# A change to a kernel

A Trainium2 kernel in raw Bass. Each change is traced through the code before it is run; then its result is given, and at the end why.

## The inputs

From the reference program:

~~~python
D_MODEL = 1024
BATCH = 1
SEQ = 512
DEPTH = 1
POOL_WIDTH = D_MODEL // 2
POOL_WINDOWS = (2, 4, 8, 16)
N_POOL_GROUPS = len(POOL_WINDOWS)
POOL_GROUP = POOL_WIDTH // N_POOL_GROUPS
N_HEADS = 8
HEAD_DIM = 64
ATTN_WIDTH = N_HEADS * HEAD_DIM
MOBA_BLOCK = 256
MOBA_TOPK = 3
Q_CHUNK = 32
D_FF = 4 * D_MODEL
N_BRANCHES = 2
IN_WIDTH = POOL_WIDTH + 3 * ATTN_WIDTH + N_BRANCHES * D_MODEL
EPS = 1e-6
NEG = -1e30
CHUNK = 64
D_CONV = D_MODEL
CONV_WIDTH = 31
SSM_EXPAND = 2
D_INNER = SSM_EXPAND * D_MODEL
N_SSM_HEADS = D_INNER // HEAD_DIM
D_STATE = 128
N_GROUPS = 4
SSM_CONV_WIDTH = 4
D_XBC = D_INNER + 2 * N_GROUPS * D_STATE
D_FF_2 = ((8 * D_MODEL // 3 + 255) // 256) * 256
IN_COLS = 2 * D_CONV + D_INNER + D_XBC + N_SSM_HEADS + 2 * D_MODEL
NORM_EPS = 1e-6
LN_EPS = 1e-5
_drawn_inputs = setup_inputs
def setup_inputs(seed=0):
    out = dict(first_inputs(seed))
    for name, value in second_inputs(seed + 1).items():
        if name != "x":
            out[name + "_2"] = value
    return out
def setup_inputs(seed=0):
    import zlib
    import numpy as np
    out = dict(_drawn_inputs(seed))
    spreads = {}
    factors = {'norm_mix_pre': 2.92,
     'b_gate': 8.0,
     'pool_scale': 3.743,
     'norm_mix_post': 3.606,
     'norm_mlp_pre': 4.129,
     'norm_mlp_post': 12.375,
     'b_ada_mix_2': 8.0,
     'norm_mix_w_2': 3.515,
     'conv_dw_b_2': 42.42,
     'conv_ln_w_2': 24.13,
     'conv_ln_b_2': 200.0,
     'ssm_conv_b_2': 59.146,
     'd_skip_2': 200.0,
     'ssm_norm_w_2': 18.254,
     'b_ada_ffn_2': 24.077,
     'norm_ffn_w_2': 8.0}
    for name, (base, spread) in spreads.items():
        noise = np.random.default_rng([zlib.crc32(name.encode()), seed]).standard_normal(out[name].shape)
        drawn = base * np.exp(spread * noise) if base else spread * noise
        out[name] = __import__('jax').numpy.asarray(drawn.astype(out[name].dtype))
    for name, factor in factors.items():
        out[name] = (out[name] * factor).astype(out[name].dtype)
    return out
~~~

## The kernel

This version passes the check below. Parts that the changes do not touch are left out, as marked.

~~~python
from contextlib import ExitStack
import numpy as np
import concourse.bass as bass
from concourse import mybir
F32 = mybir.dt.float32
F32R = mybir.dt.float32r
ACT = mybir.ActivationFunctionType
ALU = mybir.AluOpType
AX = mybir.AxisListType
P = 128
S = 512
D = 1024
KC = D // P
# ... lines 14 to 36 left out
P_WOUT = P_BRANCH + 4
P_MLP = P_WOUT + 4
MLP_GROUPS = 4
P_DT = P_MLP + MLP_GROUPS * 8
P_GRP = P_DT + 1
P_GATE = P_GRP + 8 * GROUPS
P_CONV = P_GATE + 2
P_GATE2 = P_CONV + 4
P_SSM = P_GATE2 + 2
P_WOUT2 = P_SSM + 8
P_FFN = P_WOUT2 + 4
P_END = P_FFN + FFN_GROUPS * (FC + 8)
T_PAIR = 0
T_BRANCH = T_PAIR + 8 * PAIRS
T_WOUT = T_BRANCH + 16
T_MLP = T_WOUT + 8
T_DT = T_MLP + MLP_GROUPS * 16
T_GRP = T_DT + 1
T_GATE = T_GRP + 16 * GROUPS
T_CONV = T_GATE + 4
T_GATE2 = T_CONV + 8
T_SSM = T_GATE2 + 4
T_WOUT2 = T_SSM + 16
T_FFN = T_WOUT2 + 8
T_END = T_FFN + FFN_GROUPS * (2 * FC + 8)
G_CONV_W, G_CONV_B = 0, 2 * CONV_TAPS
G_SSM_W = G_CONV_B + 2
G_SSM_B = G_SSM_W + 6 * SSM_TAPS
G_D = G_SSM_B + 6
GCOLS = G_D + 4
COLS = {}
def _cols():
    at = 0
    for name, n in [("norm_mix_pre", 8), ("b_gate", 16), ("pool_scale", 4), ("norm_mix_post", 8),
                    ("norm_mlp_pre", 8), ("norm_mlp_post", 8), ("b_ada", 48), ("norm_mix_w", 8),
                    ("norm_ffn_w", 8), ("final_norm_w", 8), ("conv_ln_w", 8), ("conv_ln_b", 8), ("ssm_norm_w", 16),
                    ("dt_bias", 1), ("a_log", 1), ("group", GCOLS * GROUPS)]:
        COLS[name] = at
        at += n
    return at
NCOL = _cols()
def build(nc, x_in, w_in, cols_in, poolw_in, ada_in, c_in, out):
    A_USE_SSM = 4 * KC
    A_USE_FFN = A_USE_SSM + KC
    B_USE_CONV = KC + MLP_GROUPS * KC
    B_USE_SSM = B_USE_CONV + KC
    B_USE_WOUT = B_USE_SSM + KC
    B_USE_FFN = B_USE_WOUT + KC
    with ExitStack() as ctx:
        def sb(name, shape, dt=F32):
            return ctx.enter_context(nc.sbuf_tensor(name, shape, dt))
        def sem(name):
            return ctx.enter_context(nc.semaphore(name))
        gemm_bank = [ctx.enter_context(nc.psum_tensor(f"gemm_bank{b}", [P, S], F32)) for b in range(4)]
        aux = [ctx.enter_context(nc.psum_tensor(f"aux_bank{b}", [P, S], F32)) for b in range(4)]
        raw = [sb(f"w_raw{s}", [P, PANEL]) for s in range(2)]
        whi = [sb(f"w_hi{s}", [P, PANEL], F32R) for s in range(2)]
        wlo = [sb(f"w_lo{s}", [P, PANEL], F32R) for s in range(2)]
        h = sb("h", [P, KC, S])
        a_hi = sb("a_hi", [P, KC, S], F32R)
        a_raw = sb("a_raw", [P, KC, S])
        a_lo = nc.alloc_sbuf_tensor_at("a_lo", [P, KC, S], F32R, offset=nc.sbuf_base - KC * S * 4)
        CHUNK = S * 4
        b_at = nc.sbuf_base
        scratch = sb("scratch", [P, 16, S])
        b_hi = nc.alloc_sbuf_tensor_at("b_hi", [P, KC, S], F32R, offset=b_at)
        b_lo = nc.alloc_sbuf_tensor_at("b_lo", [P, KC, S], F32R, offset=b_at + KC * CHUNK)
        b_raw = scratch[:, KC:2 * KC, :]
        arena_at = nc.sbuf_base
        arena = sb("arena", [P, 32, S])
        f_hi = nc.alloc_sbuf_tensor_at("f_hi", [P, FC, S], F32R, offset=arena_at)
        f_lo = nc.alloc_sbuf_tensor_at("f_lo", [P, FC, S], F32R, offset=arena_at + FC * CHUNK)
        ada_w = [arena[:, 8 + 3 * s:11 + 3 * s, :].rearrange("p a n -> p (a n)") for s in range(ADA_SLOTS)]
        c_row = arena[:, 30:32, :].rearrange("p a n -> p (a n)")
        conv_u = arena[:, 0:8, :]
        y_ssm = arena[:, 8:24, :]
        g_conv = arena[:, 24:32, :]
        g_ssm = arena[:, 0:8, :]
        ssm_out = arena[:, 16:24, :]
        ffn_t = [arena[:, 22 + s, :] for s in range(2)]
        ffn_raw = [arena[:, 24 + s, :] for s in range(2)]
        x_dt = scratch[:, 2:6, :]
        state = scratch[:, 6:9, :]
        cb = scratch[:, 9, :]
        b_t = scratch[:, 10, :]
        c_t = scratch[:, 11, :]
        b_n = sb("b_n", [P, S])[:, :]
        e_row = [scratch[:, 0, :], scratch[:, 1, :], b_t, b_n]
        ln_sq = scratch[:, 0:8, :]
        u_buf = scratch[:, 12:14, :]
        gates = arena[:, 0:16, :]
        y = arena[:, 0:8, :]
        pool_x = arena[:, 16:20, :]
        probs = [arena[:, 20:24, :], scratch[:, 4:8, :]]
        probs_t = [arena[:, 24:28, :], scratch[:, 12:16, :]]
        y_attn = arena[:, 20:28, :]
        q_s = arena[:, 28, :]
        k_s = arena[:, 29, :]
        v_s = arena[:, 30, :]
        v_n = arena[:, 31, :]
        win = [arena[:, 28, :], arena[:, 29, :]]
        tmp = sb("tmp", [P, 2, S])
        acc31 = sb("acc31", [P, 2, S])
        sq_acc = acc31[:, 0, :]
        first_sq = arena[:, 0:8, :]
        seg_pair = scratch[:, 14:16, :]
        ln_sum = b_n
        x_win = [seg_pair[:, 0, :], seg_pair[:, 1, :], state[:, 2, :]]
        dt_x = scratch[0:SSM_HEADS, 4, :]
        dt_e, dt_s, dt_q = [scratch[:, 2, c * P:(c + 1) * P] for c in range(3)]
        dt_r, dt_p = [aux[3][:, c * P:(c + 1) * P] for c in range(1, 3)]
        da_t = scratch[:, 3, 0:P]
        cum = sb("cum", [SSM_HEADS, S])
        cum_t = sb("cum_t", [P, QT * SSM_HEADS])
        dt_t = sb("dt_t", [P, QT * SSM_HEADS])
        win_t = sb("win_t", [P, QT * SSM_HEADS])
        dec_t = sb("dec_t", [P, QT * SSM_HEADS])
        cum_at = nc.sbuf_base
        cum_g, dt_g, win_g, dec_g = [sb(n, [P, QT, GH]) for n in ("cum_g", "dt_g", "win_g", "dec_g")]
        gcol = sb("gcol", [P, GCOLS])
        shift_pair = nc.alloc_sbuf_tensor_at("shift_pair", [P, 2 * KC], F32R, offset=cum_at)
        shift_row = arena[0:2, 28, 0:2 * P]
        causal = sb("causal", [P, P])
        mod_part = sb("mod_part", [P, 12])
        mod_half = sb("mod_half", [P, 1])
        mod = sb("mod", [P, 48])
        gain2 = sb("gain2", [P, 2 * KC])
        neg_exp_a = sb("neg_exp_a", [SSM_HEADS, 1])
        h_sum = sb("h_sum", [P, QT])
        new_part = sb("new_part", [P, QT])
        new_sum = aux[3][:, 0:QT]
        shift_out = new_part[:, 0:2]
        rinv2 = sb("rinv2", [P, QT])
        one_gain2 = sb("one_gain2", [P, 2])
        sq = sb("sq", [P, 2, S])
        dist_at = nc.sbuf_base
        row_b = sb("row_b", [P, 2, S])
        dist = nc.alloc_sbuf_tensor_at("dist", [P, S], F32, offset=dist_at)
        row_pair = [acc31, row_b, seg_pair]
        seg = [row_pair[hh // 2 % 3][:, hh % 2, :] for hh in range(GH)]
        cum_dram = nc.dram_tensor("cum_rows", [SSM_HEADS, S], F32, kind="Internal").ap()
        sq_sum = dist[:, :]
        y_sq = [sq[:, 0, :], sq[:, 1, :], tmp[:, 0, :], tmp[:, 1, :]]
        r_row = acc31[:, 1, :]
        cross = acc31[:, 1, :]
        cross_sum = row_b[:, 1, :]
        gained_sq = [tmp[:, 0, :], tmp[:, 1, :]]
        gained_sum = acc31[:, 0, :]
        gained_part, cross_part, sq_part = [aux[b][:, :] for b in (1, 2, 3)]
        cross_all = aux[3][:, QT:2 * QT]
        gained_all = aux[0][:, 0:2 * QT].rearrange("p (j n) -> p j n", n=2)[:, :, 1]
        squares_all = aux[0][:, 0:2 * QT].rearrange("p (j n) -> p j n", n=2)[:, :, 0]
        step3 = [tmp[:, 0, :], tmp[:, 1, :], acc31[:, 0, :]]
        pool_step = {3: arena[:, 20, :], 5: arena[:, 21, :], 7: arena[:, 22, :]}
        new_sq = [arena[:, 23 + n, :] for n in range(7)] + [aux[3][:, :]]
        first_relu = arena[:, 21, :]
        cols = sb("cols", [P, NCOL])
# ... lines 194 to 209 left out
        tile_done = sem("tile_done")
# ... lines 211 to 231 left out
        a_hi_ready = sem("a_hi_ready")
        a_lo_ready = sem("a_lo_ready")
        b_hi_ready = sem("b_hi_ready")
        b_lo_ready = sem("b_lo_ready")
# ... lines 236 to 330 left out
        ginv_ready = sem("ginv_ready")
        yop_raw = sem("yop_raw")
# ... lines 333 to 360 left out
        def _(sp):
# ... lines 362 to 379 left out
            for n, first, end in parts:
                sp.wait_ge(out_raw, KC * n + end)
                sp.dma_start(out[:, first:end, HALF[n]], a_raw[:, first:end, HALF[n]]).then_inc(out_done, 16)
# ... lines 383 to 442 left out
        def _(pe):
            def high_products(bank, slot, blocks, hi, lo, ready=None, of=slice(None)):
                for n, (blk, k) in list(enumerate(blocks))[of]:
# ... lines 446 to 448 left out
                    pe.matmul(gemm_bank[bank][:, :], whi[slot][:, w], hi[:, k, :], start=(n == 0), stop=False)
                    pe.matmul(gemm_bank[bank][:, :], whi[slot][:, w], lo[:, k, :], start=False, stop=False)
            def low_products(bank, slot, blocks, hi):
                last = len(blocks) - 1
                for n, (blk, k) in enumerate(blocks):
                    mm = pe.matmul(gemm_bank[bank][:, :], wlo[slot][:, blk * P:blk * P + P], hi[:, k, :],
                                   start=False, stop=(n == last))
                mm.then_inc(tile_done, 1)
            def tile_high(i, panel, t, p_it, t_it, blocks, hi, lo, ready=None, first=False, of=slice(None)):
# ... lines 458 to 460 left out
                high_products(t % 4, panel % 2, blocks, hi, lo, ready, of)
            def tile_low(i, panel, t, p_it, blocks, hi, first=False):
                if first:
                    pe.wait_ge(w_lo_ready, panel + p_it * i + 1)
                low_products(t % 4, panel % 2, blocks, hi)
            def tile(i, panel, t, p_it, t_it, blocks, hi, lo, ready=None, first=False):
                tile_high(i, panel, t, p_it, t_it, blocks, hi, lo, ready, first)
                tile_low(i, panel, t, p_it, blocks, hi, first)
            def tile_pair(tiles, hi, lo, hi_ready, lo_ready, low_weights_first):
                for n in range(len(tiles[0][5])):
                    pe.wait_ge(hi_ready[0], hi_ready[1] + n)
                    for i, panel, t, p_it, t_it, blocks in tiles:
# ... lines 473 to 477 left out
                        pe.matmul(gemm_bank[t % 4][:, :], whi[panel % 2][:, w], hi[:, k, :], start=(n == 0), stop=False)
                        if low_weights_first:
                            if n == 0:
                                pe.wait_ge(w_lo_ready, panel + p_it * i + 1)
                            pe.matmul(gemm_bank[t % 4][:, :], wlo[panel % 2][:, w], hi[:, k, :], start=False, stop=False)
                if not low_weights_first:
                    for i, panel, t, p_it, t_it, blocks in tiles:
                        pe.wait_ge(w_lo_ready, panel + p_it * i + 1)
                        for blk, k in blocks:
                            pe.matmul(gemm_bank[t % 4][:, :], wlo[panel % 2][:, blk * P:blk * P + P], hi[:, k, :],
                                      start=False, stop=False)
                last = len(tiles[0][5]) - 1
                for n in range(last + 1):
                    pe.wait_ge(lo_ready[0], lo_ready[1] + n)
                    for i, panel, t, p_it, t_it, blocks in tiles:
                        blk, k = blocks[n]
                        mm = pe.matmul(gemm_bank[t % 4][:, :], whi[panel % 2][:, blk * P:blk * P + P], lo[:, k, :],
# ... lines 495 to 509 left out
            def first_pair():
# ... lines 511 to 514 left out
                def highs(n):
# ... lines 516 to 519 left out
                    for k in chunks(n):
                        pe.wait_ge(a_hi_ready, k + 1)
# ... lines 522 to 553 left out
            def pair_of_heads(i, first):
# ... lines 555 to 589 left out
                def values():
                    pe.wait_ge(t_read, 9 * i + 9)
                    pe.wait_ge(b_lo_ready, i + 1)
# ... lines 593 to 615 left out
                else:
                    tile_pair([(i, 0, j, 4, 8, wide(j)) for j in range(2)], a_hi, a_lo,
                              (a_hi_ready, 1), (a_lo_ready, 1), False)
# ... lines 619 to 635 left out
            def branch_tiles(panel, t, k0):
                blocks = [[(4 * k + m, k0 + k) for k in range(4)] for m in range(4)]
                tile_pair([(0, P_BRANCH + panel, t + m, 0, 0, blocks[m]) for m in range(2)], b_hi, b_lo,
                          (b_hi_ready, k0 + 1), (b_lo_ready, k0 + 2), False)
                for m in range(2, 4):
                    tile(0, P_BRANCH + panel, t + m, 0, 0, blocks[m], b_hi, b_lo)
# ... lines 642 to 653 left out
            with pe.Fori(0, 2) as i:
                tile_pair([(i, P_WOUT, T_WOUT + j, 2, 4, wide(j)) for j in range(2)], a_hi, a_lo,
                          (a_hi_ready, KC + 1), (a_lo_ready, KC + 1), True)
# ... lines 657 to 685 left out
            def first_four():
# ... lines 687 to 690 left out
                for n, k in enumerate(NEW_ORDER):
                    pe.wait_ge(a_hi_ready, 2 * KC + n + 1)
# ... lines 693 to 721 left out
            def mlp(i, first):
                if first:
                    first_four()
                else:
                    tile_pair([(i, P_MLP, T_MLP + j, 8, 16, wide(j)) for j in range(2)], a_hi, a_lo,
                              (a_hi_ready, 2 * KC + 1), (a_lo_ready, 2 * KC + 1), True)
# ... lines 728 to 731 left out
                tile_pair([(i, P_MLP + 4, T_MLP + 8 + j, 8, 16, wide(j)) for j in range(2)], b_hi, b_lo,
                          (b_hi_ready, KC + KC * i + 1), (b_lo_ready, 1 + KC + KC * i + 1), False)
                for j in range(2, 8):
                    tile(i, P_MLP + 4 + j // 2, T_MLP + 8 + j, 8, 16, wide(j), b_hi, b_lo, first=j % 2 == 0)
# ... lines 736 to 771 left out
            def first_three():
                three = [(P_DT, T_DT, 0), (P_GRP, T_GRP, 0), (P_GRP, T_GRP + 1, 1)]
                for k in range(KC):
                    pe.wait_ge(a_hi_ready, 3 * KC + k + 1)
# ... lines 776 to 933 left out
            def full(p, t, hi, lo, hi_ready=None, lo_ready=None, low_weights_first=False):
                if hi_ready is not None:
                    tile_pair([(0, p, t + j, 0, 0, wide(j)) for j in range(2)], hi, lo, hi_ready, lo_ready,
                              low_weights_first)
                    return
                for j in range(2):
                    tile(0, p, t + j, 0, 0, wide(j), hi, lo, first=j == 0)
# ... lines 941 to 947 left out
            for m in range(4):
                full(P_CONV + m, T_CONV + 2 * m, b_hi, b_lo,
                     *((b_hi_ready, B_USE_CONV + 1), (b_lo_ready, B_USE_CONV + 2), True) if m == 0 else ())
# ... lines 951 to 959 left out
            for m in range(4):
                full(P_SSM + m, T_SSM + 2 * m, b_hi, b_lo,
                     *((b_hi_ready, B_USE_SSM + 1), (b_lo_ready, B_USE_SSM + 2), False) if m == 0 else ())
            for m in range(4):
                full(P_SSM + 4 + m, T_SSM + 8 + 2 * m, a_hi, a_lo,
                     *((a_hi_ready, A_USE_SSM + 1), (a_lo_ready, A_USE_SSM + 1), False) if m == 0 else ())
            for m in range(4):
                full(P_WOUT2 + m, T_WOUT2 + 2 * m, b_hi, b_lo,
                     *((b_hi_ready, B_USE_WOUT + 1), (b_lo_ready, B_USE_WOUT + 2), False) if m == 0 else ())
            def first_ffn_pair():
                slot = P_FFN % 2
                for k in range(KC):
                    pe.wait_ge(a_hi_ready, A_USE_FFN + k + 1)
# ... lines 973 to 1010 left out
            for grp in range(FFN_GROUPS):
                p0, t0 = P_FFN + grp * (FC + 8), T_FFN + grp * (2 * FC + 8)
                def up(i, j):
                    tile(i, p0 + j // 2, t0 + j, 2, 4, wide(j), b_hi, b_lo, first=j % 2 == 0)
                if grp == 0:
                    tile_pair([(0, p0 + 1, t0 + j, 2, 4, wide(j)) for j in (2, 3)], b_hi, b_lo,
                              (b_hi_ready, B_USE_FFN + 1), (b_lo_ready, B_USE_FFN + 2), True)
# ... lines 1018 to 1080 left out
        def _(act):
            def round_weights(i, panel, p_it, tile_t, t_it):
# ... lines 1083 to 1085 left out
                act.activation(whi[panel % 2][:, :], raw[panel % 2][:, :], ACT.Copy).then_inc(w_hi_ready, 1)
# ... lines 1087 to 1091 left out
            def roots(n, sem_, value, e=0):
                act.wait_ge(sem_, value)
# ... lines 1094 to 1103 left out
            for n in range(FIRST_PIECES):
                part = first_piece(n)
                act.wait_ge(w_part_loaded[n] if n < FIRST_PIECES - 1 else w_loaded[0], 16)
                act.activation(whi[0][:, part], raw[0][:, part], ACT.Copy) \
                    .then_inc(w_part_ready if n < FIRST_PIECES - 1 else w_hi_ready, 1)
                for k in (2 * n, 2 * n + 1):
                    act.wait_ge(x_loaded[k], 16)
                    act.activation(a_hi[:, k, :], h[:, k, :], ACT.Identity, scale=col("norm_mix_pre", k)) \
                        .then_inc(a_hi_ready, 1)
# ... lines 1113 to 1117 left out
            with act.Fori(0, PAIRS) as i:
# ... lines 1119 to 1125 left out
                def turned(n):
# ... lines 1127 to 1129 left out
                    act.activation(probs_t[head][:, j, j * P:S], bank[:, j * P:S], ACT.Copy).then_inc(t_read, 1)
# ... lines 1131 to 1135 left out
                act.activation(v_n, aux[2][:, :], ACT.Copy).then_inc(t_read, 1)
# ... lines 1137 to 1142 left out
                act.activation(chunk(b_hi, i), aux[3][:, :], ACT.Copy).then_inc(b_hi_ready, 1)
# ... lines 1144 to 1146 left out
            for m in range(KC):
# ... lines 1148 to 1151 left out
                act.activation(y_attn[:, m, :], gemm_bank[m % 4][:, :], ACT.Copy).then_inc(bank_free[m % 4], 1)
                if m % 4 == 3:
                    round_weights(0, P_BRANCH + 2 + m // 4, 0, T_BRANCH + m + 1, 0)
            for g4 in range(4):
                act.wait_ge(einsum_done, g4 + 1)
                act.activation(b_hi[:, 4 + g4, :], aux[g4][:, :], ACT.Identity, scale=col("pool_scale", g4)) \
                    .then_inc(b_hi_ready, 1)
            for m in range(KC):
                act.wait_ge(m_ready, m + 1)
                act.activation(a_hi[:, m, :], a_raw[:, m, :], ACT.Copy).then_inc(a_hi_ready, 1)
# ... lines 1162 to 1179 left out
            act.activation(r_row, aux[0][:, :], ACT.Copy).then_inc(r_copied, 1)
            for n, k in enumerate(NEW_ORDER):
                act.wait_ge(h_ready, n + 1)
                act.activation(a_hi[:, k, :], h[:, k, :], ACT.Identity, scale=col("norm_mlp_pre", k)) \
                    .then_inc(a_hi_ready, 1)
# ... lines 1185 to 1195 left out
            def mlp(i, first, last):
                for j in range(8):
# ... lines 1198 to 1200 left out
                    act.activation(b_hi[:, j, :], bank, ACT.Square).then_inc(b_hi_ready, 1)
# ... lines 1202 to 1211 left out
                for j in range(8):
# ... lines 1213 to 1225 left out
                    if last and j == KC - 1:
                        act.wait_ge(w_loaded[P_GRP % 2], 16 * (P_GRP // 2 + 1))
                        act.wait_ge(tile_done, T_DT)
                        for of, ready in ((slice(0, PANEL // 2), first_half), (slice(PANEL // 2, PANEL), w_hi_ready)):
                            act.activation(whi[P_GRP % 2][:, of], raw[P_GRP % 2][:, of], ACT.Copy).then_inc(ready, 1)
# ... lines 1231 to 1241 left out
            def operand_shifted(n, shift):
                for k in range(KC):
                    act.wait_ge(pre_raw, KC * (n - 2) + k + 1)
                    act.activation(a_hi[:, k, :], a_raw[:, k, :], ACT.Identity, bias=mod[:, shift + k:shift + k + 1]) \
                        .then_inc(a_hi_ready, 1)
# ... lines 1247 to 1265 left out
            def ssm_group(i, first, last):
# ... lines 1267 to 1300 left out
                def c4_end(n):
                    j = 4 + n
                    act.wait_ge(freed(j), free_value(T_GRP + j) + 4 * i)
                    if n < 4:
# ... lines 1305 to 1309 left out
                        act.activation(chunk(y_ssm, 4 * i + n), e_row[n % 2], ACT.Copy).then_inc(xcopy, 1)
# ... lines 1311 to 1323 left out
                act.activation(chunk(g_conv, 2 * i), src, ACT.Copy).then_inc(freed(10), 1)
                act.wait_ge(bt_done, i + 1)
                act.activation(b_n, aux[2][:, :], ACT.Copy).then_inc(bn_ready, 1)
                src = bank_of(11)
                act.activation(chunk(g_conv, 2 * i + 1), src, ACT.Copy).then_inc(freed(11), 1)
# ... lines 1329 to 1350 left out
                def z_copy(q):
                    src = bank_of(12 + q)
                    act.activation(zbuf[q], src, ACT.Copy).then_inc(freed(12 + q), 1)
# ... lines 1354 to 1368 left out
                for q in range(2):
                    act.wait_ge(u_sum_step, 2 * i + q + 1)
                    act.activation(chunk(conv_u, 2 * i + q), aux[q][:, :], ACT.Copy).then_inc(uc_ready, 1)
# ... lines 1372 to 1375 left out
                for q in range(4):
                    t = T_GRP + 12 + q
                    act.wait_ge(bank_free[t % 4], free_value(t) + 4 * i)
                    act.activation(zbuf[q], zbuf[q], ACT.Silu).then_inc(z_ready, 1)
            exp_steps()
            ssm_group(0, True, False)
            with act.Fori(1, GROUPS - 1) as i:
                ssm_group(i, False, False)
            ssm_group(GROUPS - 1, False, True)
            def after(p, t):
                round_weights(0, p + 2, 0, t + 2, 0)
            load_table(ACT.Sqrt)
            act.wait_ge(y_done, 8 * GROUPS)
            for k in range(KC):
                act.wait_ge(centered, k + 1)
                act.activation(ln_sq[:, k, :], conv_u[:, k, :], ACT.Square).then_inc(sq_ready, 1)
            after(P_GATE, T_GATE)
            roots(5, sum_done, 6, e=1)
            load_table(ACT.Silu)
            for q in range(2):
                act.wait_ge(tap[q], (CONV_TAPS - 1) * GROUPS)
            def store_gate(j):
                t = T_GATE + j
                act.wait_ge(tile_done, t + 1)
                act.activation(g_ssm[:, j, :], gemm_bank[t % 4][:, :], ACT.Copy).then_inc(bank_free[t % 4], 1)
            def silu_value(k):
                value = b_raw[:, k, :]
                act.wait_ge(b_hi_ready, B_USE_CONV + k + 1)
                act.activation(value, value, ACT.Silu, bias=col("conv_ln_b", k)).then_inc(ln_silu, 1)
            def silu_operand(k):
                act.wait_ge(ln_raw, k + 1)
                act.activation(b_hi[:, k, :], b_raw[:, k, :], ACT.Silu, bias=col("conv_ln_b", k)).then_inc(b_hi_ready, 1)
            silu_operand(0), silu_operand(1)
            store_gate(0)
            silu_operand(2), silu_operand(3)
            store_gate(1)
            for k in range(4, KC):
                silu_operand(k)
            store_gate(2)
            for k in range(5):
                silu_value(k)
            after(P_GATE + 1, T_GATE + 2)
            silu_value(5)
            store_gate(3)
            silu_value(6), silu_value(7)
            gate_values(GROUPS - 1)
            after(P_CONV, T_CONV)
            def group_squares(m):
                for k in range(4 * m, 4 * m + 4):
                    if m and k == 4 * m:
                        act.wait_ge(sq_read, m)
                    act.activation(y_sq[k % 4], y_ssm[:, k, :], ACT.Square).then_inc(sq_ready, 1)
            act.wait_ge(yz_ready, 4 * GROUPS)
            group_squares(0)
            for k in range(KC):
                act.activation(g_conv[:, k, :], g_conv[:, k, :], ACT.Sigmoid).then_inc(gc_ready, 1)
            for j in range(4):
                t = T_GATE + j
                act.wait_ge(bank_free[t % 4], free_value(t))
                act.activation(g_ssm[:, j, :], g_ssm[:, j, :], ACT.Sigmoid).then_inc(gs_ready, 1)
            def group_root(m):
                act.wait_ge(sq_read, m + 1)
                act.activation(aux[m][:, :], aux[m][:, :], ACT.Sqrt, bias=eps[:, 0:1], scale=1.0 / (4 * P)) \
                    .then_inc(groot_ready, 1)
            load_table(ACT.Sqrt)
            for m in range(4):
                if m:
                    after(P_CONV + m, T_CONV + 2 * m)
                if m < 3:
                    group_squares(m + 1)
                group_root(m)
            for m in range(2):
                for j in range(2):
                    t = T_GATE2 + 2 * m + j
                    act.wait_ge(tile_done, t + 1)
# ... lines 1451 to 1468 stand in the diff
                    act.activation(b_hi[:, k, :], b_raw[:, k, :], ACT.Copy).then_inc(b_hi_ready, 1)
                after(P_SSM + 4 + m, T_SSM + 8 + 2 * m)
            load_table(ACT.Sqrt)
            act.activation(shift_pair[:, :].rearrange("p (k n) -> p k n", n=2)[:, :, 0], mod[:, 24:24 + KC],
                           ACT.Copy).then_inc(shift_ready, 1)
            for k in range(KC):
                act.wait_ge(h_ready, 2 * KC + k + 1)
                act.wait_ge(sq_sum_step, 18 + max(k - 1, 0))
                act.activation(sq[:, k % 2, :], h[:, k, :], ACT.Square).then_inc(ysq_ready, 1)
                act.activation(a_hi[:, k, :], h[:, k, :], ACT.Identity, scale=gain2[:, KC + k:KC + k + 1]) \
                    .then_inc(a_hi_ready, 1)
                if k % 2 == 1:
                    after(P_WOUT2 + k // 2, T_WOUT2 + k - 1)
            roots(6, sum_done, 7)
            for k in range(KC):
                act.wait_ge(pre_raw, KC + k + 1)
                act.activation(b_hi[:, k, :], b_raw[:, k, :], ACT.Identity, bias=mod[:, 24 + k:24 + k + 1]) \
                    .then_inc(b_hi_ready, 1)
                if k == 0:
                    act.wait_ge(shift_done, 1)
                    act.activation(shift_row, aux[2][0:2, 0:2 * P], ACT.Copy).then_inc(shift_read, 1)
            def ffn_up(grp, i, j, p_it, t_it, n_it):
                p, t = P_FFN + grp * (FC + 8) + j, T_FFN + grp * (2 * FC + 8) + 2 * j
                n = FC * grp + j + n_it * i
                if grp or j:
                    act.wait_ge(tile_done, t + t_it * i + 1)
                    if grp or j >= 2:
                        act.wait_ge(f_lo_ready, n - 1)
                    act.activation(ffn_t[(FC * grp + j) % 2], gemm_bank[t % 4][:, :], ACT.Silu) \
                        .then_inc(bank_free[t % 4], 1)
                else:
                    round_weights(0, p + 2, 0, t + 2, 0)
                    act.wait_ge(bank_free[t % 4], free_value(t))
                    act.wait_ge(pair_scaled, 1)
                    act.activation(ffn_t[0], ffn_t[0], ACT.Silu, bias=shift_out[:, 0:1]).then_inc(pair_gate, 1)
                act.wait_ge(f_raw, n + 1)
                kk = j + n_it * i
                act.activation(chunk(f_hi, kk), ffn_raw[(FC * grp + j) % 2], ACT.Copy).then_inc(f_hi_ready, 1)
                if grp or j:
                    round_weights(i, p + 2, p_it, t + 2, t_it)
            for grp in range(FFN_GROUPS):
                ffn_up(grp, 0, 0, 0, 0, 0), ffn_up(grp, 0, 1, 0, 0, 0)
                with act.Fori(0, FC // 2 - 1) as i:
                    ffn_up(grp, i, 2, 2, 4, 2), ffn_up(grp, i, 3, 2, 4, 2)
                ffn_up(grp, 0, FC - 1, 0, 0, 0)
                p0, t0 = P_FFN + grp * (FC + 8) + FC, T_FFN + grp * (2 * FC + 8) + 2 * FC
                if grp == FFN_GROUPS - 1:
                    load_table(ACT.Sqrt)
                for k in range(KC if grp < FFN_GROUPS - 1 else KC - 1):
                    if grp == FFN_GROUPS - 1:
                        act.wait_ge(h_ready, 4 * KC + k + 1)
                        act.wait_ge(sq_sum_step, 26 + max(k - 1, 0))
                        act.activation(sq[:, k % 2, :], h[:, k, :], ACT.Square).then_inc(ysq_ready, 1)
                    if p0 + k + 2 < P_END:
                        round_weights(0, p0 + k + 2, 0, t0 + k + 1, 0)
            for n, half in enumerate(HALF):
                tiles = slice(2 * n, 2 * n + 2)
                act.wait_ge(h_ready, 5 * KC + n)
                if n == 0:
                    act.wait_ge(sq_sum_step, 32)
                act.activation(sq[:, 1, half], h[:, KC - 1, half], ACT.Square).then_inc(ysq_ready, 1)
                act.wait_ge(sum_done, 8 + n)
                act.activation(root[:, tiles], aux[0][:, tiles], ACT.Sqrt, bias=eps[:, 0:1], scale=1.0 / D) \
                    .then_inc(root_ready, 1)
        @block.vector
        def _(dve):
            def inverse(n):
                dve.wait_ge(root_ready, n + 1)
                if n:
                    dve.wait_ge(rinv_ready, n)
                dve.reciprocal((rinv2 if n == 4 else rinv)[:, :], root[:, :]).then_inc(rinv_ready, 1)
            def normed_shifted(n, q, base, part):
                inverse(n)
                dve.wait_ge(r_ready, n + 1)
                for k in range(KC):
                    dve.scalar_tensor_tensor(a_raw[:, k, :], h[:, k, :],
                                             gain2[:, KC * part + k:KC * part + k + 1], aux[1][:, :],
                                             ALU.mult, ALU.mult).then_inc(pre_raw, 1)
                for k in range(KC):
                    dve.wait_ge(a_hi_ready, base + k + 1)
                    dve.scalar_tensor_tensor(a_lo[:, k, :], a_raw[:, k, :],
                                             mod[:, 24 * part + k:24 * part + k + 1], a_hi[:, k, :].bitcast(F32),
                                             ALU.add, ALU.subtract).then_inc(a_lo_ready, 1)
            def low_parts(use, gain, chunks=range(KC)):
                for k in chunks:
                    dve.wait_ge(a_hi_ready, use + k + 1)
# ... lines 1555 to 1565 left out
            dve.sem_inc(b_lo_ready, 1)
# ... lines 1567 to 1598 left out
            with dve.Fori(0, PAIRS) as i:
# ... lines 1600 to 1638 left out
                dve.wait_ge(b_hi_ready, i + 1)
                dve.tensor_tensor(chunk(b_lo, i), aux[3][:, :], chunk(b_hi, i).bitcast(F32), ALU.subtract) \
                    .then_inc(b_lo_ready, 1)
# ... lines 1642 to 1673 left out
            for g in range(4):
                dve.wait_ge(b_hi_ready, 4 + g + 1)
                dve.scalar_tensor_tensor(b_lo[:, 4 + g, :], aux[g][:, :], col("pool_scale", g),
                                         b_hi[:, 4 + g, :].bitcast(F32), ALU.mult, ALU.subtract).then_inc(b_lo_ready, 1)
            gated_attention(KC - 1)
            dve.wait_ge(gate_ready, 2 * KC)
            for m in range(KC):
# ... lines 1681 to 1684 left out
                dve.tensor_tensor(a_raw[:, m, :], gates[:, 8 + m, :], bank, ALU.add).then_inc(m_ready, 1)
                dve.wait_ge(m_ready, m + 1)
                dve.sem_inc(bank_free[m % 4], 1)
                for k in range(max(m - 1, 0), m if m < KC - 1 else KC):
                    dve.wait_ge(a_hi_ready, KC + k + 1)
                    dve.tensor_tensor(a_lo[:, k, :], a_raw[:, k, :], a_hi[:, k, :].bitcast(F32), ALU.subtract) \
# ... lines 1691 to 1746 left out
            def mlp(i, first, last):
                for j in range(8):
# ... lines 1749 to 1751 left out
                    value = first_relu if first and j == 0 else bank
                    dve.scalar_tensor_tensor(value, bank, 0.0, r_row, ALU.max, ALU.mult).then_inc(relu_ready, 1)
# ... lines 1754 to 1760 left out
                    dve.tensor_tensor(b_lo[:, j, :], value, b_hi[:, j, :].bitcast(F32), ALU.subtract) \
                        .then_inc(b_lo_ready, 1)
                    if not (first and j == 0):
                        dve.wait_ge(b_lo_ready, 1 + KC + KC * i + j + 1)
# ... lines 1765 to 1819 left out
            def new_operand(k):
                dve.wait_ge(h_ready, KC + k + 1)
                dve.scalar_tensor_tensor(a_raw[:, k, :], h[:, k, :], gain2[:, k:k + 1], aux[2][:, :],
# ... lines 1823 to 1845 left out
            for k in range(KC):
                dve.wait_ge(a_hi_ready, 3 * KC + k + 1)
                dve.scalar_tensor_tensor(a_lo[:, k, :], a_raw[:, k, :], mod[:, k:k + 1], a_hi[:, k, :].bitcast(F32),
# ... lines 1849 to 1986 left out
                                  causal[:, :].unsqueeze(1).to_broadcast([P, QT, P]), ALU.mult).then_inc(cbm_ready, 1)
                dve.wait_ge(cbm_ready, i + 1)
                for n in range(3):
                    next_state(n)
                    if n < 2:
                        taps(2)
                for k in range(GH // 2):
                    weigh(2 * k), weigh(2 * k + 1)
                    if k:
                        skip(k - 1)
                    taps(4)
                assert next_tap == [CONV_TAPS, CONV_TAPS]
                for q in range(2):
                    dve.wait_ge(tap[q], (CONV_TAPS - 1) * (i + 1))
                for q in range(2):
                    if first and q == 0:
                        dve.tensor_copy(u_sum, aux[q][:, :]).then_inc(u_sum_step, 1)
                    else:
                        dve.wait_ge(u_sum_step, 2 * i + q)
                        dve.tensor_tensor(u_sum, u_sum, aux[q][:, :], ALU.add).then_inc(u_sum_step, 1)
                skip(3)
                if not last:
                    gated_outputs(i)
            def gated_outputs(i):
                for q in range(4):
                    dve.wait_ge(z_ready, 4 * i + q + 1)
                    dve.wait_ge(yskip, 4 * i + q + 1)
                    yk = chunk(y_ssm, 4 * i + q)
                    dve.tensor_tensor(yk, yk, [tmp[:, 0, :], tmp[:, 1, :], sq[:, 0, :], sq[:, 1, :]][q], ALU.mult) \
                        .then_inc(yz_ready, 1)
            softplus_steps()
            ssm_group(0, True, False)
            with dve.Fori(1, GROUPS - 1) as i:
                ssm_group(i, False, False)
            ssm_group(GROUPS - 1, False, True)
            dve.wait_ge(mean_spread, 1)
            for k in range(KC + 2):
                if k < KC:
                    dve.scalar_tensor_tensor(conv_u[:, k, :], aux[1][:, :], -1.0 / D, conv_u[:, k, :],
                                             ALU.mult, ALU.add).then_inc(centered, 1)
                if k >= 7:
                    dve.wait_ge(sq_ready, SQ_LN + k - 1)
                    if k == 7:
                        dve.tensor_tensor(ln_sum, ln_sq[:, 4, :], ln_sq[:, 5, :], ALU.add).then_inc(ln_sum_step, 1)
                    else:
                        dve.wait_ge(ln_sum_step, k - 7)
                        dve.tensor_tensor(ln_sum, ln_sum, ln_sq[:, k - 2, :], ALU.add).then_inc(ln_sum_step, 1)
            dve.wait_ge(ln_low_step, 3)
            dve.wait_ge(ln_sum_step, 3)
            dve.tensor_tensor(ln_sum, ln_sum, ln_sq[:, 0, :], ALU.add).then_inc(ln_sum_step, 1)
            inverse(5)
            dve.wait_ge(r_ready, 6)
            dve.wait_ge(centered, KC)
            for k in range(KC):
                dve.scalar_tensor_tensor(b_raw[:, k, :], conv_u[:, k, :], col("conv_ln_w", k), aux[1][:, :],
                                         ALU.mult, ALU.mult).then_inc(ln_raw, 1)
            for k in range(KC):
                dve.wait_ge(ln_silu, k + 1)
                dve.tensor_tensor(b_lo[:, k, :], b_raw[:, k, :], b_hi[:, k, :].bitcast(F32),
                                  ALU.subtract).then_inc(b_lo_ready, 1)
            gated_outputs(GROUPS - 1)
            def group_inverse(m):
                dve.wait_ge(groot_ready, m + 1)
                dve.reciprocal(aux[m][:, :], aux[m][:, :]).then_inc(ginv_ready, 1)
            for k in range(KC):
                t = T_CONV + k
                if k % 2 == 0:
                    for n in range(1, 4):
                        dve.wait_ge(sq_ready, 4 * KC + 2 * k + n)
                        if n > 1:
                            dve.wait_ge(group_step, 3 * (k // 2) + n - 1)
                        dve.tensor_tensor(y_sq[0], y_sq[0], y_sq[n], ALU.add).then_inc(group_step, 1)
                dve.wait_ge(gc_ready, k + 1)
                dve.wait_ge(tile_done, t + 1)
                dve.tensor_tensor(g_conv[:, k, :], g_conv[:, k, :], gemm_bank[t % 4][:, :], ALU.mult) \
# ... lines 2062 to 2081 stand in the diff
            for k in range(KC + 1):
                if k < KC:
                    t = T_SSM + 8 + k
                    t1 = T_SSM + k
                    dve.wait_ge(tile_done, t + 1)
                    dve.wait_ge(bank_free[t1 % 4], free_value(t1))
                    dve.tensor_tensor(ssm_out[:, k, :], ssm_out[:, k, :], gemm_bank[t % 4][:, :], ALU.add) \
                        .then_inc(bank_free[t % 4], 1)
                    dve.wait_ge(bank_free[t % 4], free_value(t))
                    dve.tensor_tensor(ssm_out[:, k, :], ssm_out[:, k, :], g_ssm[:, k, :], ALU.mult).then_inc(ssm_step, 1)
                    dve.wait_ge(ssm_step, k + 1)
                    dve.tensor_tensor(b_raw[:, k, :], ssm_out[:, k, :], g_conv[:, k, :], ALU.add).then_inc(merged, 1)
                if k >= 1:
                    dve.wait_ge(b_hi_ready, B_USE_WOUT + k)
                    dve.tensor_tensor(b_lo[:, k - 1, :], b_raw[:, k - 1, :], b_hi[:, k - 1, :].bitcast(F32),
                                      ALU.subtract).then_inc(b_lo_ready, 1)
            def add_gated(k, t, part, n, done_count):
                dve.wait_ge(tile_done, done_count)
                dve.wait_ge(h_ready, n - KC + 1)
                hk = chunk(h, k)
                c = 24 * part + 16 + k
                g_ = mod[:, c:c + 1] if isinstance(c, int) else mod[:, bass.ds(c, 1)]
                dve.scalar_tensor_tensor(hk, gemm_bank[t % 4][:, :], g_, hk, ALU.mult, ALU.add).then_inc(h_ready, 1)
                dve.wait_ge(h_ready, n + 1)
                dve.sem_inc(bank_free[t % 4], 1)
            def add_square(k, first, n):
                dve.wait_ge(ysq_ready, n + k + 1)
                dve.wait_ge(sq_sum_step, first + k)
                dve.tensor_tensor(sq_sum, sq_sum, sq[:, k % 2, :], ALU.add).then_inc(sq_sum_step, 1)
            dve.memset(sq_sum, 0.0).then_inc(sq_sum_step, 1)
            def plain_low(k):
                dve.wait_ge(a_hi_ready, A_USE_FFN + k + 1)
                dve.scalar_tensor_tensor(a_lo[:, k, :], h[:, k, :], gain2[:, KC + k:KC + k + 1],
                                         a_hi[:, k, :].bitcast(F32), ALU.mult, ALU.subtract).then_inc(a_lo_ready, 1)
            shift_of = shift_pair[:, :].rearrange("p (k n) -> p k n", n=2)
            dve.wait_ge(shift_ready, 1)
            dve.tensor_tensor(shift_of[:, :, 1], mod[:, 24:24 + KC], shift_of[:, :, 0].bitcast(F32),
                              ALU.subtract).then_inc(shift_ready, 1)
            for k in range(KC):
                add_gated(k, T_WOUT2 + k, 0, 2 * KC + k, T_WOUT2 + k + 1)
                if k >= 1:
                    add_square(k - 1, 18, 16)
                    plain_low(k - 1)
            dve.wait_ge(ysq_ready, 24)
            dve.wait_ge(sq_sum_step, 25)
            dve.tensor_tensor(sq_sum, sq_sum, sq[:, 1, :], ALU.add).then_inc(ffn_squares, 1)
            plain_low(KC - 1)
            dve.wait_ge(b_lo_ready, B_USE_WOUT + 1 + KC)
            dve.wait_ge(h_ready, 3 * KC)
            inverse(6)
            dve.wait_ge(r_ready, 7)
            for k in range(KC):
                dve.scalar_tensor_tensor(b_raw[:, k, :], h[:, k, :], gain2[:, KC + k:KC + k + 1], aux[1][:, :],
                                         ALU.mult, ALU.mult).then_inc(pre_raw, 1)
            for k in range(KC):
                dve.wait_ge(b_hi_ready, B_USE_FFN + k + 1)
                dve.scalar_tensor_tensor(b_lo[:, k, :], b_raw[:, k, :], mod[:, 24 + k:24 + k + 1],
                                         b_hi[:, k, :].bitcast(F32), ALU.add, ALU.subtract).then_inc(b_lo_ready, 1)
            def first_ffn_up():
                gate, value = gemm_bank[T_FFN % 4][:, :], gemm_bank[(T_FFN + 1) % 4][:, :]
                dve.wait_ge(shift_done, 2)
                dve.tensor_copy(shift_out, aux[3][:, 0:2]).then_inc(pair_scaled, 1)
                dve.wait_ge(tile_done, T_FFN + 2)
                dve.tensor_copy(ffn_t[1], aux[1][:, :]).then_inc(pair_scaled, 1)
                dve.wait_ge(pair_scaled, 2)
                dve.tensor_tensor(ffn_t[0], gate, ffn_t[1], ALU.mult).then_inc(bank_free[T_FFN % 4], 1)
                dve.tensor_tensor(value, value, ffn_t[1], ALU.mult).then_inc(pair_scaled, 1)
                dve.wait_ge(pair_scaled, 3)
                dve.wait_ge(pair_gate, 1)
                dve.scalar_tensor_tensor(ffn_raw[0], value, shift_out[:, 1:2], ffn_t[0], ALU.add, ALU.mult) \
                    .then_inc(f_raw, 1)
                dve.wait_ge(f_raw, 1)
                dve.sem_inc(bank_free[(T_FFN + 1) % 4], 1)
                dve.wait_ge(f_hi_ready, 1)
                dve.tensor_tensor(f_lo[:, 0, :], ffn_raw[0], f_hi[:, 0, :].bitcast(F32), ALU.subtract) \
# ... lines 2157 to 2199 left out
            def result(n, chunks):
                dve.wait_ge(r_ready, 8 + n)
                for k in chunks:
                    if k == KC - 1:
                        dve.wait_ge(h_ready, 5 * KC + n)
                    dve.scalar_tensor_tensor(a_raw[:, k, HALF[n]], h[:, k, HALF[n]], col("final_norm_w", k),
# ... lines 2206 to 2295 left out
~~~

## The check

Each version is built for the chip and then run in the instruction-level simulator with its race detector on. The run must end, and the outputs must be finite and agree with the reference within bounds. A version can fail by a data race, a semaphore race, a deadlock, NaN or inf, wrong values, a read of memory that it has not written, or a refusal by the build. The simulator fills memory that was never written with NaN and refuses most reads of bytes that still belong to an earlier tile.

## Change 1, to the kernel above

~~~diff
--- before.py
+++ after.py
@@ -1451,18 +1451,18 @@
                     act.activation(g_ssm[:, 4 + 2 * m + j, :], gemm_bank[t % 4][:, :], ACT.Sigmoid) \
                         .then_inc(bank_free[t % 4], 1)
                 after(P_GATE2 + m, T_GATE2 + 2 * m)
-                for k in range(4 * m, 4 * m + 4):
+                for k in range(KC if m == 0 else 0):
                     act.wait_ge(yop_raw, k + 1)
                     act.activation(b_hi[:, k, :], b_raw[:, k, :], ACT.Copy).then_inc(b_hi_ready, 1)
-            for k in range(KC):
-                act.wait_ge(yop_raw, KC + k + 1)
-                act.activation(a_hi[:, k, :], a_raw[:, k, :], ACT.Copy).then_inc(a_hi_ready, 1)
             for m in range(4):
                 for j in range(2):
                     t = T_SSM + 2 * m + j
                     act.wait_ge(tile_done, t + 1)
                     act.activation(ssm_out[:, 2 * m + j, :], gemm_bank[t % 4][:, :], ACT.Copy).then_inc(bank_free[t % 4], 1)
                 after(P_SSM + m, T_SSM + 2 * m)
+                for k in range(KC if m == 0 else 0):
+                    act.wait_ge(yop_raw, KC + k + 1)
+                    act.activation(a_hi[:, k, :], a_raw[:, k, :], ACT.Copy).then_inc(a_hi_ready, 1)
             for m in range(4):
                 for k in range(2 * m, 2 * m + 2):
                     act.wait_ge(merged, k + 1)
@@ -2062,20 +2062,22 @@
                     .then_inc(bank_free[t % 4], 1)
                 if k in (3, 5):
                     group_inverse(k // 2 - 1)
-            def y_operand(first, value, hi, hi_sem, hi_base, lo, lo_sem, inverses):
+            def y_operand(first, value, hi, hi_sem, hi_base, lo, lo_sem, inverses, then=()):
                 dve.wait_ge(ginv_ready, inverses)
                 for k in range(KC):
                     f = first + k
                     dve.scalar_tensor_tensor(value[:, k, :], y_ssm[:, f, :], col("ssm_norm_w", f),
                                              aux[f // 4][:, :], ALU.mult, ALU.mult).then_inc(yop_raw, 1)
+                for m in then:
+                    group_inverse(m)
                 for k in range(KC):
                     dve.wait_ge(hi_sem, hi_base + k + 1)
                     dve.tensor_tensor(lo[:, k, :], value[:, k, :], hi[:, k, :].bitcast(F32),
                                       ALU.subtract).then_inc(lo_sem, 1)
             dve.wait_ge(ln_silu, KC)
             dve.wait_ge(tile_done, T_GATE2)
-            y_operand(0, b_raw, b_hi, b_hi_ready, B_USE_SSM, b_lo, b_lo_ready, 2)
-            group_inverse(2), group_inverse(3)
+            y_operand(0, b_raw, b_hi, b_hi_ready, B_USE_SSM, b_lo, b_lo_ready, 2, (2,))
+            group_inverse(3)
             dve.wait_ge(tile_done, T_SSM)
             dve.wait_ge(b_lo_ready, B_USE_SSM + 1 + KC)
             y_operand(8, a_raw, a_hi, a_hi_ready, A_USE_SSM, a_lo, a_lo_ready, 4)
~~~

### Trace

1. Diff, hunk by hunk.
 - ACT, gate loop: `for k in range(KC if m == 0 else 0)` copies all eight `b_raw` chunks into `b_hi` in trip m=0. It touches `yop_raw` 1..8 and `b_hi_ready`.
 - ACT, block before the ssm loop removed: eight waits `yop_raw, KC + k + 1`, with `a_raw` to `a_hi` and `a_hi_ready`.
 - ACT, ssm loop: that block now stands at the end of trip m=0, behind two copies into `ssm_out` and `after(P_SSM, T_SSM)`.
 - DVE, `y_operand`: a new argument `then` runs `group_inverse(m)` between the raw products and the low parts. It touches `aux[2]`, `groot_ready`, `ginv_ready`.
 - DVE, calls: the first gets `(2,)`; `group_inverse(3)` stays behind it.

2. First hunk: can ACT stall for ever on `yop_raw` 5..8 in trip m=0? The DVE producer waits `ginv_ready` 2, `ln_silu` KC and `tile_done` T_GATE2, then issues eight products without a wait between them. `ginv_ready` 2 comes from `group_inverse(0)` and `(1)` at k=3 and k=5 of the conv loop, both fed by `group_root(0)` and `(1)`, which ACT issued before the gate loop. None of these needs gate tiles 2 or 3 to be evacuated. Trip m=1 is only delayed.

3. Does PE starve meanwhile? Gate tiles T_GATE2+2 and +3 use panel P_GATE2+1, rounded by `after(P_CONV + 3, ...)`, which is earlier on ACT. `after(P_GATE2, ...)` rounds P_SSM and still stands before the copies. P_SSM+1 is rounded at the end of trip m=1, which waits for gate tiles and on weights. PE can finish the gate tiles without the delayed instructions, so no cycle appears.

4. Are `b_hi` chunks 4..7 overwritten while PE still reads them? The conv tiles read `b_hi`, and ACT has already waited `tile_done` T_GATE2+2 in trip m=0, so all eight conv tiles are complete. The gate-2 products are in left-out lines. The earlier version overwrote chunks 0..3 at the same point while gate tiles 2 and 3 were pending, and the DVE wait `tile_done, T_SSM` guards `a_raw`, which lies on `a_lo`. That suggests those tiles read the `a` operand, though the deciding call is not printed.

5. DVE `then=(2,)`: `group_inverse(2)` waits `groot_ready` 3 and takes the reciprocal of `aux[2]` in place. `group_root(2)` is issued by ACT before the gate loop, so the wait can be met. The first `y_operand` reads `aux[0]` and `aux[1]` (f=0..7, f//4=0,1), not `aux[2]`. The second call waits `ginv_ready` 4, which counts calls 0,1,2,3 in order. Reciprocal from PSUM to PSUM has one PSUM input and fp32 output, as before. This part closes.

6. Moved `a_hi` block: deadlock? It needs `yop_raw` 9..16. DVE gives these after `tile_done` T_SSM and `b_lo_ready` B_USE_SSM+1+KC; the latter needs all eight `b_hi`, issued by ACT in gate trip 0. On PE, tiles T_SSM+4 and +5 need the banks of T_SSM and T_SSM+1, freed by ACT before the moved block, and panel P_SSM+2 rounded by `after(P_SSM, ...)`, also before it. Tiles T_SSM+6 and +7 merely wait for trip m=1. T_SSM+8 waits for `a_hi`, which follows trip 0. No cycle.

7. The removed block carried eight waits on `yop_raw`. What did they order besides `a_raw`? A product's increment of `yop_raw` also says its reads are complete, and the product reads `y_ssm[:, f, :]`. The views are `y_ssm = arena[:, 8:24, :]` and `ssm_out = arena[:, 16:24, :]`. Hence `y_ssm[:, 8, :]` is arena chunk 16, the same bytes as `ssm_out[:, 0, :]`, and f=8..15 covers exactly `ssm_out` 0..7.
 Before: ACT passed `yop_raw` 16 before the first `ssm_out` write, so every read of y_ssm chunks 8..15 was over. Now that wait no longer stands in front.

8. Trip m=0 with numbers: j=0, t=T_SSM. ACT waits `tile_done` T_SSM+1, then writes `ssm_out[:, 0, :]`, arena 16. j=1 waits T_SSM+2 and writes arena 17. DVE reads arena 16 in `y_operand(8, ...)` at k=0 (f=8, signalling `yop_raw` 9) and arena 17 at k=1 (f=9, signalling 10). ACT first waits for `yop_raw` 9 after both writes.

9. Could tile T_SSM's completion imply the DVE reads? PE's first ssm pair waits `b_lo_ready` from B_USE_SSM+2 up through eight values, so it finishes after the DVE low part k=7 has landed. After that low part DVE still runs `group_inverse(3)`, the wait for `tile_done` T_SSM, the wait `b_lo_ready`, and only then the f=8 product. PE needs nothing from those instructions. The chain runs b_lo k=7 to PE tile end to ACT write on one side, and b_lo k=7 to reciprocal to f=8 read on the other; the two sides are unordered.
 The overview page of the Trainium skill says the engines run in parallel and synchronize only through semaphores, so no other order exists between ACT and DVE here.

10. Could another ACT wait help? Between gate trip 1 and the first `ssm_out` write ACT waits on gate `tile_done`, on weights, and on `yop_raw` up to 8 only. A hidden PE wait in left-out lines 951 to 959 could in principle order it, but none is shown.

11. Later trips: m=1..3 write arena 18..23 after the moved block has passed `yop_raw` 16, so only arena 16 and 17 are exposed. `merged` and the final ssm loop keep their own waits on `bank_free`, and `a_lo` still follows `a_hi_ready`.

12. Weighing: no deadlock and no illegal operand were found. The one fault is an unordered DVE read against an ACT write on arena chunks 16 and 17. It exists on every schedule as a missing order, and wrong values would follow only where the write lands first. The race detector is expected to report it first.

Verdict before the run: it fails with a data race (chance of passing: 4 in 100).

### Result

The version failed with a data race.

~~~text
RaceCondition: Single-core race (core 0)
WRITE(arena) without proper synchronization with prior op READ(arena) which is DVE instruction #1187, but this WRITE is only synchronized with DVE instructions through #1185.
Prior Instruction I-10030 : DVE TensorScalarPtr wait:S[ginv_ready]>=4 out=[dt.float32@a_raw_set:[[4096, 128], [1, 512]]] in=[dt.float32@arena_set+8192:[[16384, 128], [1, 512]], dt.float32@cols_set+148:[[550, 128], [1, 1]], dt.float32@aux_bank2_set:[[512, 128], [1, 512]]] op0=AluOpType.mult reverse0=False op1=AluOpType.mult reverse1=False apply_transpose=False is_tensor_scalar_addr=False is_scalar_tensor_tensor=True is_tensor_tensor_scan=False negate_second_output=False  update:S[yop_raw]++1
Current Instruction I-7393 : ACT Activation wait:S[tile_done]>=202 out=[dt.float32@arena_set+8192:[[16384, 128], [1, 512]]] in=[dt.float32@gemm_bank1_set:[[512, 128], [1, 512]], 0, 1, 0] func=ActivationFunctionType.Copy  update:S[bank_free1]++1
~~~

## Trying a fix

Steps 7 to 9 found it: the ACT write at `arena_set+8192`, chunk 16, after `tile_done` 202 is unordered with DVE read #1187. Each `ssm_out` write must follow its chunk's `yop_raw` count, 9 upward; a wait there keeps the moved copies where they are.

~~~diff
--- before.py
+++ after.py
@@ -1459,4 +1459,5 @@
                     t = T_SSM + 2 * m + j
                     act.wait_ge(tile_done, t + 1)
+                    act.wait_ge(yop_raw, KC + 2 * m + j + 1)
                     act.activation(ssm_out[:, 2 * m + j, :], gemm_bank[t % 4][:, :], ACT.Copy).then_inc(bank_free[t % 4], 1)
                 after(P_SSM + m, T_SSM + 2 * m)
~~~

Chunk 16 + c is read by the product that raises `yop_raw` to 9 + c, and ACT now waits for that count before writing it. The DVE products need `tile_done` T_SSM, the eight `b_lo` parts and `ginv_ready` 4, all fed by earlier ACT work, so no cycle is expected. The waits of the later trips are already met by the moved block. The remaining risk is a second race, likely on `b_hi` chunks 4 to 7, should an unprinted reader exist. Chance of passing: 93 in 100.

The patched version passed the check.

The pass confirms the missing order. The waits on `yop_raw` 9 and 10 cure the race on arena chunks 16 and 17; those of trips m=1 to 3 are already met and add nothing. The two copies give up their freedom to run before the DVE products. One wait for 10 before the loop would also do. The forecast's unprinted `b_hi` reader is a guess, no hunk was run alone, and the patched version was not run on a chip.

## Why change 1 failed

The deciding rule comes from the code and the overview page of the Trainium skill: engines run in parallel and only semaphores order them. Before the change, `act.wait_ge(yop_raw, KC + k + 1)` up to 16 stood in front of the first `ssm_out` write and covered all reads of the overlaid `y_ssm` chunks. A chip shares the hazard; corruption needs the write to land before the read (not run).

The trace in hindsight. Steps 7 to 9 decided it: the overlay, the removed wait up to 16, and the two unordered chains after the k=7 low part.

Step 10 is false in "`yop_raw` up to 8 only" as a wait "Between gate trip 1 and the first `ssm_out` write": those waits stand in gate trip 0, since trip 1 runs `range(0)`. The wait on `tile_done` T_SSM+1, which step 10 leaves out, does stand in that span.

Step 10's doubt about a hidden PE wait is settled for arena 16: none ordered the pair. Step 11's arena 17 is likely the same race, but the message does not name it. Step 4 leaned on the unprinted operand of the gate-2 tiles; the patched version keeps that hunk and passed, which supports the step's conclusion.

To carry over. When a block of semaphore waits is moved later on an engine, list the reads and writes that it used to precede, in overlaid buffers too, and check that each is still ordered with every conflicting access that another engine makes to those bytes.
